# A change to a kernel

A Trainium2 kernel in raw Bass. Each change is traced through the code before it is run; then its result is given, and at the end why.

## The inputs

From the reference program:

~~~python
D_MODEL = 1024
BATCH = 1
SEQ = 256
DEPTH = 2
DEC_BATCH = 8
DEC_SEQ = 8
PAST_LEN = 1024
PAGE_SIZE = 128
N_META = 16
EPS = 1e-6
POOL_WINDOWS = (2, 4, 8, 16)
N_POOL_GROUPS = len(POOL_WINDOWS)
POOL_GROUP = D_MODEL // N_POOL_GROUPS
POOL_BUF = max(POOL_WINDOWS) - 1
N_HEADS = 16
Q_LORA = 384
KV_LORA = 256
QK_NOPE = 64
QK_ROPE = 32
V_HEAD = 64
ROPE_BASE = 10000.0
Q_BLOCK = 128
ATTN_SCALE = (QK_NOPE + QK_ROPE) ** -0.5
D_FF = 2816
N_EXPERTS = 8
TOP_K = 2
N_POOL_LAYERS = (DEPTH + 1) // 2
N_ATTN_LAYERS = DEPTH // 2
kernel_name = 'hybrid_pool_mla_moe_step'
~~~

The reference program's inputs, by name, type and shape:

~~~text
x_prompt: float32 [1, 256, 1024]
x_sample: float32 [8, 8, 1024]
cache_ckv: float32 [1, 81, 128, 256]
cache_kpe: float32 [1, 81, 128, 32]
state_pool: float32 [1, 8, 15, 1024]
page_table: int32 [8, 8]
meta_tokens: float32 [16, 1024]
g_mix: float32 [2, 1024]
g_ffn: float32 [2, 1024]
g_final: float32 [1024]
pool_w: float32 [1, 4, 256, 256]
pool_scale: float32 [1, 1024]
mla_w_in: float32 [1, 1024, 672]
mla_g_q: float32 [1, 384]
mla_g_kv: float32 [1, 256]
mla_w_uq: float32 [1, 384, 1536]
mla_w_uk: float32 [1, 256, 16, 64]
mla_w_uv: float32 [1, 256, 16, 64]
mla_w_o: float32 [1, 1024, 1024]
ffn_w_gate: float32 [1, 1024, 2816]
ffn_w_up: float32 [1, 1024, 2816]
ffn_w_down: float32 [1, 2816, 1024]
moe_w_router: float32 [1, 1024, 8]
moe_b_router: float32 [1, 8]
moe_w_gate: float32 [1, 8, 1024, 2816]
moe_w_up: float32 [1, 8, 1024, 2816]
moe_w_down: float32 [1, 8, 2816, 1024]
~~~

## The kernel

This version passes the check below. Parts that the changes do not touch are left out, as marked.

~~~python
from contextlib import ExitStack
import numpy as np
import concourse.bass as bass
from concourse import mybir
F32 = mybir.dt.float32
F32R = mybir.dt.float32r
BF16 = mybir.dt.bfloat16
I32 = mybir.dt.int32
ALU = mybir.AluOpType
ACT = mybir.ActivationFunctionType
AX = mybir.AxisListType
P = 128
D = 1024
KD = D // P
# ... lines 15 to 17 left out
T = SMP + TP
NT = 3
TT = T // NT
# ... lines 21 to 24 left out
QL, KL, NOPE, ROPE, VH = 384, 256, 64, 32, 64
# ... lines 26 to 33 left out
NE = 8
CAP = 128
MAXI = 2 * T // CAP + NE
NEG = -1e30
LOW = -3e38
CW = 256
# ... lines 40 to 69 left out
    put("iota", np.tile(np.arange(P), (P, 1)))
# ... lines 71 to 105 left out
def program(nc, a, o):
    ctx = ExitStack()
    top = [16640]
    def place(name, shape, dtype, off=None):
        n = 4 * int(np.prod(shape[1:]))
        if off is None:
            off = top[0]
            top[0] += (n + 31) // 32 * 32
        return nc.alloc_sbuf_tensor_at(name, shape, dtype, offset=off)
    X = place("X", [TT, NT, D], F32)
    H_OFF = top[0]
    HN = place("HN", [TT, NT, D], F32)
    HT_OFF = top[0]
# ... lines 119 to 121 left out
    SCR = place("SCR", [P, D], F32)
    G_OFF = top[0]
    G = [place(f"G{i}", [TT, D], F32) for i in range(3)]
    GQ = place("GQ", [TT, QL], F32)
    GKV = place("GKV", [TT, KL], F32)
    SS = place("SS", [TT, 32], F32)
    RS = place("RS", [TT, 32], F32)
    ZB = place("ZB", [1, 512], BF16)
    RPS = [place(f"RPS{i}", [P, 8], F32) for i in range(4)]
# ... lines 131 to 136 stand in the diff
    def area():
        cur = [A]
        def get(name, shape, dtype=F32, off=None):
            if off is not None:
                return place(name, shape, dtype, off)
            n = (4 * int(np.prod(shape[1:])) + 31) // 32 * 32
            t = place(name, shape, dtype, cur[0])
            cur[0] += n
            assert cur[0] <= END, (name, cur[0] - END)
            return t
        get.cur = cur
        return get
    get = area()
# ... lines 150 to 162 left out
    get = area()
    get.cur[0] = FFN_END
    ST = get("ST", [NB * BUF, D])
# ... lines 166 to 169 left out
    get = area()
# ... lines 171 to 187 left out
    KVN = get("KVN", [TT, NT, KV])
    CKT = get("CKT", [P, 2, T])
    KPT = get("KPT", [QH, T])
    PR = place("PR", [TT, NT, PROJ], F32, H_OFF)
# ... lines 192 to 199 left out
    WO = place("WO", [P, KD, D], F32, S5)
# ... lines 201 to 203 left out
    OLT = place("OLT", [P, 2, H, SMP], F32, S11)
    QR = place("QR", [TT, 4, H, HALF], F32, SCR_OFF)
    KR = place("KR", [TT, 4, HALF], F32, SCR_OFF + 2048)
    get = area()
    get.cur[0] = FFN_END
# ... lines 209 to 214 stand in the diff
    ATH = [place("ATH0", [P, 2, CAP], F32R, H_OFF + 9216), place("ATH1", [P, 2, CAP], F32R, HT_OFF + 9600)]
    ATL = [place("ATL0", [P, 2, CAP], F32R, H_OFF + 10240), get("ATL1", [P, 2, CAP], F32R)]
    YH = place("YH", [P, D], F32R, G_OFF)
    YL = place("YL", [P, D], F32R, G_OFF + 4096)
    SEL = place("SEL", [TT, NT, CAP], F32R, HT_OFF)
    G1 = place("G1", [P, T], F32, HT_OFF + 1536)
    G2 = place("G2", [P, T], F32, HT_OFF + 2880)
    W1 = place("W1", [P, T], F32, HT_OFF + 4224)
    W2 = place("W2", [P, T], F32, HT_OFF + 5568)
    SWH = place("SWH", [P, T], F32R, HT_OFF + 6912)
    SWL = place("SWL", [P, T], F32R, HT_OFF + 8256)
# ... lines 226 to 233 stand in the diff
    IE = place("IE", [1, MAXI, NE], F32, G_OFF + 1216)
    EF = place("EF", [1, MAXI], F32, G_OFF + 1664)
    DG = place("DG", [TT, TT], F32, G_OFF + 1728)
    ONE = place("ONE", [TT, P], F32, G_OFF + 2176)
    EI = get("EI", [1, MAXI], I32)
    NI = get("NI", [1, 2], I32)
    PJ = get("PJ", [P, 1])
    PS = ctx.enter_context(nc.psum_tensor("PS", [P, 8, 512], F32))
    def sem(name):
        return ctx.enter_context(nc.semaphore(name))
    def cn(name, rows=P):
        return (CP if name in dict(_WP) else CN)[0:rows, COL[name][0]:COL[name][1]]
    ident = cn("ident")
    x_in, consts_in, gains_in = sem("x_in"), sem("consts_in"), sem("gains_in")
    gain1_in, gain4_in, smallgains_in = sem("gain1_in"), sem("gain4_in"), sem("smallgains_in")
    gain3_in = sem("gain3_in")
    pool_in = sem("pool_in")
    gu_in = [sem(f"gu_in{i}") for i in range(RING_D)]
    dn_in = [sem(f"dn_in{i}") for i in range(RING_D)]
    raw_in = [sem(f"raw_in{i}") for i in range(RING)]
    unit_high, unit_low, unit_used = sem("unit_high"), sem("unit_low"), sem("unit_used")
    win_in, wuq_in, wuk_in, wuv_in, wo_in = (sem(n) for n in ("win_in", "wuq_in", "wuk_in", "wuv_in", "wo_in"))
    cache_in = [sem(f"cache_in{i}") for i in range(3)]
# ... lines 257 to 265 stand in the diff
        sem(n) for n in ("gate_mm", "silu_done", "act_made", "act_high", "act_low"))
    stored = sem("stored")
    dve_step = sem("dve_step")
    act_step = sem("act_step")
    inverse_root, inverse_root_qk = [sem(f"inverse_root{i}") for i in range(5)], sem("inverse_root_qk")
    pool_step = sem("pool_step")
# ... lines 272 to 278 left out
        link.n = n
        return link
    proj_mm, proj_out = sem("proj_mm"), sem("proj_out")
    sq_q = sem("sq_q")
    latent_ready, cq_ready = sem("latent_ready"), sem("cq_ready")
    lat_t, lat_e = sem("lat_t"), sem("lat_e")
    q_mm, q_ev, q_rot, qt_t, qt_act, qt_dve = (sem(n) for n in ("q_mm", "q_ev", "q_rot", "qt_t", "qt_act", "qt_dve"))
    k_mm, k_ev, kpe_copied, v_mm, v_ev, uk_t, uk_ev, ql_mm, ql_ev, qp_copied = (
# ... lines 287 to 301 stand in the diff
        cols = slice(c * CW, (c + 1) * CW)
        if c >= RING_D:
            sp.wait_ge(unit_used, 3 * (c - RING_D) + 2)
        for g, w in enumerate(("ffn_w_gate", "ffn_w_up")):
            sp.dma_start(PAIR[slot][:, :, g, :], a[w][0, :, cols].rearrange("(k p) f -> p k f", p=P)).then_inc(gu_in[slot], 16)
        if c >= RING_D:
            sp.wait_ge(unit_used, 3 * (c - RING_D) + 3)
        sp.dma_start(RAW[3 * slot + 2][:, :].rearrange("p (j d) -> p j d", d=D),
                     a["ffn_w_down"][0, cols, :].rearrange("(j p) d -> p j d", p=P)).then_inc(dn_in[slot], 16)
    def load_unit(sp, e, n):
        (c, u), slot = UNITS[n], n % RING
        cols, one = slice(c * CW, (c + 1) * CW), bass.ds(e, 1)
# ... lines 314 to 318 left out
        else:
            to = RAW[slot][:, :].rearrange("p (k g f) -> p k g f", g=2, f=CW)
            for g, w in enumerate(("moe_w_gate", "moe_w_up")):
                sp.dma_start(to[:, :, g, :], a[w][0, one, u * (D // 2):(u + 1) * (D // 2), cols]
# ... lines 323 to 332 left out
    def _(sp):
        sp.dma_start(X[0:SMP, 0, :], a["x_sample"].rearrange("b s d -> (b s) d")).then_inc(x_in, 16)
        sp.dma_start(X[SMP:SMP + META, 0, :], a["meta_tokens"]).then_inc(x_in, 16)
        sp.dma_start(X[SMP + META:TT, 0, :], a["x_prompt"][0, 0:TT - SMP - META, :]).then_inc(x_in, 16)
        for t in (1, 2):
            r = t * TT - SMP - META
            sp.dma_start(X[:, t, :], a["x_prompt"][0, r:r + TT, :]).then_inc(x_in, 16)
        sp.dma_start(G[0][:, :], a["g_mix"][0:1, :].partition_broadcast(TT)).then_inc(gains_in, 16)
# ... lines 341 to 343 left out
        sp.dma_start(PW[:, :, :], a["pool_w"][0].rearrange("g (c p) n -> p (g c) n", p=P)).then_inc(pool_in, 16)
        sp.dma_start(G[1][:, :], a["pool_scale"][0:1, :].partition_broadcast(TT)).then_inc(gains_in, 16)
        sp.dma_start(G[2][:, :], a["g_ffn"][0:1, :].partition_broadcast(TT)).then_inc(gains_in, 16)
        sp.dma_start(PAGES[:, :], a["page_table"].rearrange("(o b) p -> o (b p)", o=1)).then_inc(pages_in, 16)
        sp.dma_start(GQ[:, :], a["mla_g_q"][0:1, :].partition_broadcast(TT)).then_inc(smallgains_in, 16)
# ... lines 349 to 354 stand in the diff
            load_dense(sp, c, c % RING_D)
        sp.wait_ge(unit_used, NU)
        sp.dma_start(WIN[:, :, :], a["mla_w_in"][0].rearrange("(k p) n -> p k n", p=P)).then_inc(win_in, 16)
        sp.dma_start(WUQ[:, :, :], a["mla_w_uq"][0].rearrange("(k p) n -> p k n", p=P)).then_inc(wuq_in, 16)
        sp.wait_ge(x_dense, NT)
        sp.dma_start(G[2][:, :], a["g_ffn"][1:2, :].partition_broadcast(TT)).then_inc(gain3_in, 16)
# ... lines 361 to 379 left out
        sp.wait_ge(s_oc, H // 2)
        sp.wait_ge(qp_copied, 1)
        sp.dma_start(WO[:, :, :], a["mla_w_o"][0].rearrange("(k p) n -> p k n", p=P)).then_inc(wo_in, 16)
        for b in range(3, NB):
# ... lines 384 to 391 stand in the diff
        sp.dma_start(G[2][:, :], a["g_final"].rearrange("(a d) -> a d", a=1).partition_broadcast(TT)).then_inc(gain4_in, 16)
        def load_rest(e, j):
            for n in range(RING, NU):
                sp.wait_ge(unit_used, NU * (j + 1) + n - RING + 1)
# ... lines 396 to 398 left out
        with sp.Fori(0, before_last) as j:
            e = sp.value_load(EI[0:1, bass.ds(j, 1)], min_val=0, max_val=NE - 1)
            e_next = sp.value_load(EI[0:1, 1:MAXI][:, bass.ds(j, 1)], min_val=0, max_val=NE - 1)
# ... lines 402 to 405 left out
        e = sp.value_load(EI[0:1, bass.ds(before_last, 1)], min_val=0, max_val=NE - 1)
        load_rest(e, before_last)
    @block.gpsimd
    def _(pool):
        count = [0]
        def store(dst, src):
            count[0] += 16
            pool.dma_start(dst, src).then_inc(stored, 16)
# ... lines 414 to 416 left out
        def inverse_roots(i, step, width, done):
            cols = slice(i, i + step * (width - 1) + 1, step)
            steps[0] += 1
            nc.gpsimd.tensor_scalar(RS[:, cols], SS[:, cols], EPS, None, ALU.add).then_inc(pool_step, 1)
            pool.wait_ge(pool_step, steps[0])
            nc.gpsimd.tensor_tensor(RS[:, cols], RS[:, cols], NHALF[:, 0:width], ALU.pow).then_inc(done, 1)
# ... lines 423 to 459 left out
    def _(act):
        link = linker(act, act_step)
# ... lines 462 to 468 left out
        def turn_out(n, dst):
            for d in range(1, KD, 2):
                act.wait_ge(turned[n], d + 1)
                nc.scalar.copy(dst[:, d, :], PS[:, d, 0:T]).then_inc(turned_act[n], 1)
        def split_high(dst, src, n, loaded, count):
# ... lines 474 to 476 left out
            nc.scalar.copy(dst, src).then_inc(unit_high, 1)
        squares_of(0, lambda t: act.wait_ge(x_in, 16 * 5))
        for d in range(1, KD, 2):
            act.wait_ge(pool_mm, d + 1)
            nc.scalar.copy(DT[:, d, :], PS[:, d, 0:T]).then_inc(pool_act, 1)
# ... lines 482 to 484 left out
        for d in range(KD):
            act.wait_ge(turned[1], d + 1)
            nc.scalar.copy(HTH[:, d, :], PS[:, d, 0:T]).then_inc(turned_act[1], 1)
        def dense_step(c, q, fills, last):
            nxt = (c + 1) % RING_D
            for j in range(2):
# ... lines 491 to 494 left out
                nc.scalar.copy(AH[:, j, :], AF[:, :]).then_inc(act_high, 1)
# ... lines 496 to 506 left out
        for t in range(NT):
# ... lines 508 to 510 left out
            nc.scalar.copy(PR[:, t, 512:PROJ], PS[0:TT, 2 * t + 1, 0:PROJ - 512]).then_inc(proj_out, 1)
# ... lines 512 to 519 left out
        for t in range(NT):
            for i in range(2):
                act.wait_ge(q_mm, 3 * t + i + 1)
                nc.scalar.copy(Q[:, t, i * 512:(i + 1) * 512], PS[0:TT, q_bank(t, i), :]).then_inc(q_ev, 1)
        for h in range(1, H, 2):
            act.wait_ge(qt_t, h + 1)
            nc.scalar.copy(QTR[:, h, :], PS[0:QH, h % 8, 0:T]).then_inc(qt_act, 1)
        for h in range(H):
            act.wait_ge(k_mm, h + 1)
            nc.scalar.copy(KT[0:NOPE, h, :], PS[0:NOPE, h % 4, 0:TP]).then_inc(k_ev, 1)
        for h in range(H):
            for c in range(2):
                n = 2 * h + c
                if n % 4 == 3:
                    act.wait_ge(uk_t, n + 1)
                    src = PS[0:NOPE, 4 + n // 4 % 2, :].rearrange("p (i x) -> p i x", i=2)
                    nc.scalar.copy(UKT[:, h - 1:h + 1, :], src).then_inc(uk_ev, 4)
        def latent_out(b):
            act.wait_ge(d_olt, b + 1)
            nc.scalar.copy(OLT[:, :, :, b * NS:(b + 1) * NS],
                           PS[:, 2, 2 * P:4 * P].rearrange("p (c h s) -> p c h s", c=2, h=H)).then_inc(d_olc, 1)
        def cache_out(b, g):
            act.wait_ge(d_ct, 6 * b + g + 1)
            part, half = g // 2, g % 2
            lo, hi = (NOPE, QH) if part == 2 else (0, P)
            nc.scalar.copy(CT[b % 2][lo:hi, part, half * 512:half * 512 + 512], PS[lo:hi, 3 + g % 2, :]).then_inc(d_cte_act, 1)
        for g in CTE_ACT:
            cache_out(0, g)
        for u in range(NAU + 2):
# ... lines 549 to 555 left out
            if u >= 2:
                w = u - 2
                act.wait_ge(s_pt, w + 1)
                if AU[w][0] == "head":
                    nc.scalar.copy(PPT[w % 2][:, :], PS[:, 3 + w % 2, 0:384]).then_inc(s_ptc, 2)
                else:
                    nc.scalar.copy(PPT[w % 2][:, 0:256], PS[:, 3 + w % 2, 0:256]).then_inc(s_ptc, 1)
                    nc.scalar.copy(PPT[w % 2][0:16, 256:384], PS[0:16, 3 + w % 2, 256:384]).then_inc(s_ptc, 1)
        for b in range(NB):
# ... lines 565 to 567 left out
            act.wait_ge(d_nm, b + 1)
            nc.scalar.activation(PD[:, 0:PAST], PS[:, 0:2, :].rearrange("p b n -> p (b n)"), ACT.Exp, scale=SCALE,
                                 bias=DS[:, 3:4], accum_out=DS[:, 4:5]).then_inc(d_exp, 1)
            nc.scalar.activation(PD[:, PAST:PAST + NS], DM[:, :], ACT.Exp, scale=SCALE,
                                 bias=DS[:, 3:4], accum_out=DS[:, 5:6]).then_inc(d_exp, 1)
            act.wait_ge(d_pt, 3 * b + 1)
            nc.scalar.copy(PDT[:, 0:4, :].rearrange("p a q -> p (a q)"), PS[:, 5, :]).then_inc(d_ptc_act, 1)
# ... lines 575 to 579 left out
        for g in range(2):
            act.wait_ge(do_mm, g + 1)
            nc.scalar.copy(OT[:, 4 * g:4 * g + 4, 0:SMP], PS[:, g, 0:4 * SMP].rearrange("p (k t) -> p k t", k=4)).then_inc(do_ev, 1)
        squares_of(3, lambda t: act.wait_ge(x_mixed, t + 1))
        turn_out(3, HT)
        for t in range(NT):
            act.wait_ge(normed[3], t + 1)
            nc.scalar.copy(HNH[:, t, :], HN[:, t, :]).then_inc(hn_high, 1)
        act.wait_ge(r_dve, 1)
        nc.scalar.activation(RC[:, 6:8, :], RC[:, 4:6, :], ACT.Exp).then_inc(r_act, 1)
        for i in range(4):
# ... lines 591 to 607 stand in the diff
                           32 * (NU // RING * j + n // RING + 1))
            split(0)
            split(1)
            sums_out(NU * (j + 1))
            split(2)
            split(3)
            for c in range(NC):
                act.wait_ge(unit_used, NU * (j + 1) + UNITS.index((c, 1)) + 1)
                if c:
                    act.wait_ge(i_a, NC * j + c)
                nc.scalar.activation(EG[:, :], PS[:, c % 3, 0:CW], ACT.Silu).then_inc(i_sg, 1)
                if c >= 1:
                    act.wait_ge(i_t, NC * j + c)
                    nc.scalar.copy(ATH[(c - 1) % 2][:, :, :].rearrange("p k c -> p (k c)"), PS[:, 3, 0:CW]).then_inc(i_ath, 1)
                for n in splits_after(c):
                    split(n)
# ... lines 624 to 629 stand in the diff
    @block.vector
    def _(dve):
        link = linker(dve, dve_step)
        V_ = nc.vector
        link(V_.memset(ZB[:, :], 0.0))
        def norm(n, gain):
            for t in range(NT):
                i = 3 * n + t
                dve.wait_ge(inverse_root[n], t + 1)
                V_.scalar_tensor_tensor(out=HN[:, t, :], in0=X[:, t, :], scalar=RS[:, i:i + 1], in1=gain,
                                        op0=ALU.mult, op1=ALU.mult).then_inc(normed[n], 1)
        def turn_out(n, dst):
            for d in range(0, KD, 2):
                dve.wait_ge(turned[n], d + 1)
                V_.tensor_copy(dst[:, d, :], PS[:, d, 0:T]).then_inc(turned_dve[n], 1)
        def split_low(dst, src, high, n):
            dve.wait_ge(unit_high, n + 1)
            V_.tensor_tensor(dst, src, high.bitcast(F32), ALU.subtract).then_inc(unit_low, 1)
# ... lines 648 to 652 left out
        for t in range(NT):
            for half in range(2):
                dve.wait_ge(pool_y, 2 * t + half + 1)
                cols = slice(half * 512, half * 512 + 512)
                link(V_.tensor_tensor(PTMP[:, :], PS[0:TT, 2 * t + half, :], G[1][:, cols], ALU.mult))
                ins = V_.tensor_tensor(X[:, t, cols], X[:, t, cols], PTMP[:, :], ALU.add)
                if half == 0:
# ... lines 660 to 666 left out
        for d in range(KD):
            dve.wait_ge(turned_act[1], d + 1)
            V_.tensor_tensor(HTL[:, d, :], PS[:, d, 0:T], HTH[:, d, :].bitcast(F32), ALU.subtract)\
              .then_inc(turned_dve[1], 1)
        def dense_step(c, q, last):
            nxt = (c + 1) % RING_D
            for j in range(2):
# ... lines 674 to 680 left out
                V_.tensor_tensor(AF[:, :], SG[:, :], PS[:, 1, 0:T], ALU.mult).then_inc(act_made, 1)
                dve.wait_ge(act_high, tile + 1)
                V_.tensor_tensor(AL[:, j, :], AF[:, :], AH[:, j, :].bitcast(F32), ALU.subtract).then_inc(act_low, 1)
# ... lines 684 to 693 left out
        for t in range(NT):
            for half in range(2):
                cols = slice(half * 512, half * 512 + 512)
# ... lines 697 to 707 left out
        for t in range(NT):
            dve.wait_ge(inverse_root_qk, t + 1)
            dve.wait_ge(proj_out, t + 1)
            V_.scalar_tensor_tensor(out=PR[:, t, 0:QL], in0=PR[:, t, 0:QL], scalar=RS[:, 15 + t:16 + t],
                                    in1=GQ[:, :], op0=ALU.mult, op1=ALU.mult).then_inc(cq_ready, 1)
# ... lines 713 to 720 left out
            V_.tensor_tensor(KVN[:, t, KL + HALF:KV], KR[:, 2, :], KR[:, 3, :], ALU.add).then_inc(latent_ready, 1)
# ... lines 722 to 753 left out
        for i, (p0, rows) in enumerate(KB):
            for half in range(2):
                n = 2 * i + half
                dve.wait_ge(v_mm, n + 1)
                V_.tensor_copy(V[0:rows, i, half * 512:(half + 1) * 512], PS[0:rows, 6 + half, :]).then_inc(v_ev, 1)
# ... lines 759 to 763 left out
        def cache_out(b, g):
            dve.wait_ge(d_ct, 6 * b + g + 1)
            part, half = g // 2, g % 2
            lo, hi = (NOPE, QH) if part == 2 else (0, P)
            V_.tensor_copy(CT[b % 2][lo:hi, part, half * 512:half * 512 + 512], PS[lo:hi, 3 + g % 2, :]).then_inc(d_cte_dve, 1)
        for g in CTE_DVE:
            cache_out(0, g)
        for u in range(NAU + 4):
            if u < NAU:
# ... lines 773 to 780 left out
                V_.tensor_scalar(st[:, 2:2 + len(parts)], st[:, 0:len(parts)], -SCALE, None, ALU.mult).then_inc(s_nm, 1)
# ... lines 782 to 794 left out
        def latent_output(b):
            dve.wait_ge(d_o, b + 1)
            V_.tensor_scalar(OL[:, :], PS[:, 7, 0:KL], DS[:, 7:8], None, ALU.mult).then_inc(d_ol, 1)
        for b in range(NB):
            if b:
                latent_output(b - 1)
            dve.wait_ge(d_s, b + 1)
# ... lines 802 to 804 left out
            V_.tensor_scalar(DS[:, 3:4], DS[:, 2:3], -SCALE, None, ALU.mult).then_inc(d_nm, 1)
# ... lines 806 to 808 left out
            dve.wait_ge(d_exp, 2 * b + 2)
            link(V_.tensor_tensor(DS[:, 6:7], DS[:, 4:5], DS[:, 5:6], ALU.add))
            link(V_.reciprocal(DS[:, 7:8], DS[:, 6:7]))
            dve.wait_ge(d_pt, 3 * b + 2)
            V_.tensor_copy(PDT[:, 4:8, :].rearrange("p a q -> p (a q)"), PS[:, 6, :]).then_inc(d_ptc_dve, 1)
            dve.wait_ge(d_pt, 3 * b + 3)
            V_.tensor_copy(PDT[0:NS, 8, :], PS[0:NS, 2, P:2 * P]).then_inc(d_ptc_dve, 1)
# ... lines 816 to 818 left out
        for t in range(NT):
            for half in range(2):
                cols = slice(half * 512, half * 512 + 512)
                dve.wait_ge(wo_mm, 2 * t + half + 1)
# ... lines 823 to 831 left out
        for t in range(NT):
            dve.wait_ge(hn_high, t + 1)
            V_.tensor_tensor(HNL[:, t, :], HN[:, t, :], HNH[:, t, :].bitcast(F32), ALU.subtract).then_inc(hn_low, 1)
# ... lines 835 to 844 left out
        dve.wait_ge(router_in, 32)
# ... lines 846 to 854 left out
        link(V_.scalar_tensor_tensor(out=rt(4), in0=rt(3), scalar=LOW, in1=rt(1), op0=ALU.mult, op1=ALU.add))
# ... lines 856 to 860 left out
        link(V_.tensor_tensor(rc(4), rc(8), rc(10), ALU.subtract))
        V_.tensor_tensor(rc(5), rc(9), rc(10), ALU.subtract).then_inc(r_dve, 1)
        V_.tensor_tensor(rt(8), rt(3), rt(5), ALU.add).then_inc(diag_made, 1)
        dve.wait_ge(r_act, 1)
        link(V_.tensor_tensor(rc(10), rc(6), rc(7), ALU.add))
        link(V_.reciprocal(rc(11), rc(10)))
        link(V_.tensor_tensor(rc(6), rc(6), rc(11), ALU.mult))
        link(V_.tensor_tensor(rc(7), rc(7), rc(11), ALU.mult))
        dve.wait_ge(r_cnt_mm, 1)
        link(V_.tensor_copy(rt(9), PS[0:TT, 1, 0:NT * NE].rearrange("p (t e) -> p t e", t=NT)))
        link(V_.tensor_copy(TO[:, 0, :], PS[:, 2, 0:NE]))
        link(V_.tensor_scalar(TO[:, 1, :], TO[:, 0, :], 0.0, None, ALU.is_gt))
        for m in range(1, NT):
            link(V_.scalar_tensor_tensor(out=TO[:, 1, :], in0=TO[:, 0, :], scalar=float(m * CAP), in1=TO[:, 1, :],
                                         op0=ALU.is_gt, op1=ALU.add))
        link(V_.tensor_scalar(TO[:, 1, 0:1], TO[:, 1, 0:1], 1.0, None, ALU.max))
        link(V_.tensor_copy(TO[:, 2, :], TO[:, 1, :]))
        for e in range(1, NE):
            link(V_.tensor_tensor(TO[:, 2, e:e + 1], TO[:, 2, e:e + 1], TO[:, 2, e - 1:e], ALU.add))
        link(V_.tensor_tensor(TO[:, 3, :], TO[:, 2, :], TO[:, 1, :], ALU.subtract))
        V_.tensor_scalar(NI[0:1, 1:2], TO[0:1, 2, NE - 1:NE], -1.0, None, ALU.add)
        V_.tensor_copy(NI[0:1, 0:1], TO[0:1, 2, NE - 1:NE]).then_inc(items_known, 1)
        link(V_.tensor_tensor(IE[:, :, :], CN[0:1, COL["items"][0]:COL["items"][1]].unsqueeze(2).to_broadcast([1, MAXI, NE]),
                              TO[0:1, 2:3, :].to_broadcast([1, MAXI, NE]), ALU.is_ge))
        link(V_.tensor_reduce(EF[:, :], IE[:, :, :], AX.X, ALU.add))
        V_.tensor_scalar(EI[:, :], EF[:, :], float(NE - 1), None, ALU.min).then_inc(items_known, 1)
        link(V_.tensor_scalar(TO[:, 4, :], TO[:, 3, :], float(CAP), None, ALU.mult))
        link(V_.tensor_tensor(rt(9), rt(9), TO[0:TT, 4:5, :].to_broadcast([TT, NT, NE]), ALU.add))
        for i, hot in ((8, 3), (9, 5)):
            link(V_.tensor_tensor(rt(6), rt(9), rt(hot), ALU.mult))
            link(V_.tensor_reduce(rc(i), rt(6), AX.X, ALU.add))
        for i, c in enumerate((8, 9, 6, 7)):
            for t in range(NT):
                n = NT * i + t
                if n:
                    dve.wait_ge(r_cnt_mm, 1 + n)
# ... lines 897 to 940 stand in the diff
                split_low(LOW_[n % RING][:, :], RAW[n % RING][:, :], UH[n % HIGH][:, :], NU * (j + 1) + n)
            split(0)
            split(1)
            sums_low(j)
            split(2)
            split(3)
            for c in range(NC):
                dve.wait_ge(i_sg, NC * j + c + 1)
                if c:
                    dve.wait_ge(i_t, NC * j + c)
# ... lines 951 to 970 stand in the diff
    def _(pe):
        mm = nc.tensor.matmul
        def turn(n):
            for d in range(KD):
                for t in range(NT):
                    if d == 0:
                        pe.wait_ge(normed[n], t + 1)
                    ins = nc.tensor.transpose(PS[:, d, t * TT:(t + 1) * TT], HN[:, t, d * P:(d + 1) * P],
                                              ident[0:TT, 0:TT])
                ins.then_inc(turned[n], 1)
        def three(out, wh, wl, xh, xl, start, stop):
            mm(out, wh, xh, start=start, stop=False, skip_group_check=True)
            mm(out, wh, xl, start=False, stop=False, skip_group_check=True)
            return mm(out, wl, xh, start=False, stop=stop, skip_group_check=True)
# ... lines 985 to 987 left out
        pm = [cn("pm0", TT).rearrange("p (g t) -> p g t", g=4), cn("pm1", TT).rearrange("p (g t) -> p g t", g=4)]
        tail = cn("ptail", TT).rearrange("p (g t) -> p g t", g=4)
        state = cn("pstate", NB * BUF).rearrange("p (g t) -> p g t", g=4)
        for d in range(KD):
            g, cols = d // 2, slice(d * P, (d + 1) * P)
            for t in range(NT):
                mm(PS[:, d, t * TT:(t + 1) * TT], HN[:, t, cols], pm[min(t, 1)][:, g, :], start=(t == 0), stop=False,
                   skip_group_check=True)
            for t in range(NT - 1):
                mm(PS[:, d, (t + 1) * TT:(t + 1) * TT + 16], HN[:, t, cols], tail[:, g, :], start=False, stop=False,
                   skip_group_check=True)
            mm(PS[:, d, 0:SMP], ST[:, cols], state[:, g, :], start=False, stop=True,
               skip_group_check=True).then_inc(pool_mm, 1)
        pe.wait_ge(pool_act, KD // 2)
        pe.wait_ge(pool_dve, KD // 2)
        for t in range(NT):
            for half in range(2):
                for gg in range(2):
                    g = 2 * half + gg
# ... lines 1007 to 1011 left out
        pe.wait_ge(turned_act[1], KD)
        pe.wait_ge(turned_dve[1], KD)
# ... lines 1014 to 1016 left out
        def dense_step(c, q):
# ... lines 1018 to 1028 left out
            for j in range(2):
                pe.wait_ge(act_low, 2 * q + j + 1)
                for t in range(NT):
                    for n in range(2):
                        cols = slice(j * D + n * 512, j * D + n * 512 + 512)
# ... lines 1034 to 1043 left out
        pe.wait_ge(turned_act[2], KD // 2)
        pe.wait_ge(turned_dve[2], KD // 2)
# ... lines 1046 to 1054 left out
        for n in range(6):
            rows = QH if n == 5 else P
            for t in range(NT):
                src = PR[:, t, n * P:(n + 1) * P] if n < 3 else KVN[:, t, (n - 3) * P:(n - 2) * P] if n < 5 \
# ... lines 1059 to 1100 left out
        for n in range(2 * H):
# ... lines 1102 to 1104 left out
            nc.tensor.transpose(PS[0:NOPE, 4 + n // 4 % 2, (n % 4) * P:(n % 4 + 1) * P],
                                WUK[:, c, h * NOPE:(h + 1) * NOPE], ident).then_inc(uk_t, 1)
# ... lines 1107 to 1115 left out
        def turn_cache(b, g):
            part, half = g // 2, g % 2
# ... lines 1118 to 1128 left out
            ins.then_inc(d_ct, 1)
# ... lines 1130 to 1134 left out
        pe.wait_ge(d_cte_dve, 3)
        pe.wait_ge(d_cte_act, 3)
# ... lines 1137 to 1182 left out
        def latent_turn(b):
            pe.wait_ge(d_ol, b + 1)
            for c in range(2):
                ins = nc.tensor.transpose(PS[:, 2, (2 + c) * P:(3 + c) * P], OL[:, c * P:(c + 1) * P], ident)
            ins.then_inc(d_olt, 1)
        for b in range(NB):
            pe.wait_ge(d_cte_act, 3 * b + 3)
            pe.wait_ge(d_cte_dve, 3 * b + 3)
            for n in range(3):
                width = 512 if n < 2 else NS
                if n == 2 and b >= 2:
                    pe.wait_ge(d_olc, b - 1)
# ... lines 1195 to 1199 left out
            ins.then_inc(d_s, 1)
# ... lines 1201 to 1205 left out
            pe.wait_ge(d_exp, 2 * b + 2)
            for n in range(2):
# ... lines 1208 to 1210 left out
                ins.then_inc(d_pt, 1)
            nc.tensor.transpose(PS[0:NS, 2, P:2 * P], PD[:, PAST:PAST + NS], ident).then_inc(d_pt, 1)
# ... lines 1213 to 1215 left out
            pe.wait_ge(d_ptc_act, b + 1)
            pe.wait_ge(d_ptc_dve, 2 * b + 2)
# ... lines 1218 to 1221 left out
            mm(PS[:, 7, 0:KL], PDT[0:NS, NPG, :], KNEW[:, b, :], start=False, stop=True).then_inc(d_o, 1)
        pe.wait_ge(d_olc, NB - 1)
        latent_turn(NB - 1)
        pe.wait_ge(d_olc, NB)
        for h in range(H):
            lo = h % 2 * VH
            for c in range(2):
                ins = mm(PS[lo:lo + VH, h // 8, (h // 2 % 4) * SMP:(h // 2 % 4 + 1) * SMP],
                         WUV[:, c, h * VH:(h + 1) * VH], OLT[:, c, h, :], start=(c == 0), stop=(c == 1),
                         skip_group_check=True)
# ... lines 1232 to 1235 left out
        for t in range(NT):
            for half in range(2):
                for k in range(KD):
                    ins = mm(PS[0:TT, 2 + 2 * t + half, :], OT[:, k, t * TT:(t + 1) * TT],
                             WO[:, k, half * 512:(half + 1) * 512], start=(k == 0), stop=(k == KD - 1))
# ... lines 1241 to 1243 left out
        pe.wait_ge(turned_act[3], KD // 2)
        pe.wait_ge(turned_dve[3], KD // 2)
        pe.wait_ge(router_in, 32)
        for t in range(NT):
            for k in range(KD):
                ins = mm(PS[0:TT, 0, t * NE:(t + 1) * NE], HT[:, k, t * TT:(t + 1) * TT], WR[:, k, :],
# ... lines 1250 to 1252 left out
        for t in range(NT):
            for s in range(t + 1):
                mm(PS[0:TT, 1, t * NE:(t + 1) * NE], ONE[:, 0:TT] if s < t else cn("upper", TT), RT[:, 8, s, :],
                   start=(s == 0), stop=(s == t))
        for s in range(NT):
            ins = mm(PS[:, 2, 0:NE], ONE[:, :], RT[:, 8, s, :], start=(s == 0), stop=(s == NT - 1))
        ins.then_inc(r_cnt_mm, 1)
        for i in range(4):
            for t in range(NT):
                pe.wait_ge(diag_made, 2 + NT * i + t)
# ... lines 1263 to 1287 stand in the diff
        n_items = pe.value_load(NI[0:1, 0:1], min_val=1, max_val=MAXI)
# ... lines 1289 to 1294 stand in the diff
                    n = UNITS.index((c, u))
                    pe.wait_ge(unit_low, NU * (j + 1) + n + 1)
                    for k in range(KD // 2):
                        kk = u * KD // 2 + k
                        cols = slice(k * 2 * CW, (k + 1) * 2 * CW)
                        ins = three(PS[:, c % 3, :], XH[:, kk, :], XL[:, kk, :], UH[n % HIGH][:, cols],
                                    LOW_[n % RING][:, cols], kk == 0, kk == KD - 1)
                    ins.then_inc(unit_used, 1)
            def turn_act(c):
                pe.wait_ge(i_a, NC * j + c + 1)
                if c:
                    pe.wait_ge(i_atl, NC * j + c)
                for i in range(CW // P):
                    ins = nc.tensor.transpose(PS[:, 3, i * P:(i + 1) * P], EA[:, i * P:(i + 1) * P], ident)
                ins.then_inc(i_t, 1)
            def down(c):
                n = UNITS.index((c, 2))
                pe.wait_ge(i_atl, NC * j + c + 1)
                pe.wait_ge(unit_low, NU * (j + 1) + n + 1)
                for i in range(CW // P):
                    for h in range(2):
                        cols = slice(i * D + h * 512, i * D + h * 512 + 512)
# ... lines 1317 to 1337 stand in the diff
CTE_ACT, CTE_DVE = (0, 1, 5), (2, 3, 4)
def splits_after(c):
# ... lines 1340 to 1347 stand in the diff
        "g_mix", "g_ffn", "g_final", "pool_w", "pool_scale",
        "mla_w_in", "mla_g_q", "mla_g_kv", "mla_w_uq", "mla_w_uk", "mla_w_uv", "mla_w_o",
        "ffn_w_gate", "ffn_w_up", "ffn_w_down",
        "moe_w_router", "moe_b_router", "moe_w_gate", "moe_w_up", "moe_w_down"]
_OUTS = [("y_prompt", (1, SEQ, D)), ("y_sample", (NB, NS, D)),
         ("ckv_prompt", (1, 1, TP, KL)), ("kpe_prompt", (1, 1, TP, ROPE)), ("pool_prompt", (1, 1, BUF, D)),
         ("ckv_sample", (1, NB, NS, KL)), ("kpe_sample", (1, NB, NS, ROPE)), ("pool_sample", (1, NB, BUF, D))]
# ... lines 1355 to 1369 left out
~~~

## The check

Each version is built for the chip and then run in the instruction-level simulator with its race detector on. The run must end, and the outputs must be finite and agree with the reference within bounds. A version can fail by a data race, a semaphore race, a deadlock, NaN or inf, wrong values, a read of memory that it has not written, or a refusal by the build. The simulator fills memory that was never written with NaN and refuses most reads of bytes that still belong to an earlier tile.

## Change 1, to the kernel above

~~~diff
--- before.py
+++ after.py
@@ -131,6 +131,8 @@
     DS = place("DS", [P, 8], F32)
     DM = place("DM", [P, NS], F32)
     PAGES = place("PAGES", [1, NB * NPG], I32)
+    WR = place("WR", [P, KD, NE], F32)
+    BR = place("BR", [TT, NE], F32)
     NHALF = place("NHALF", [TT, 2], F32)
     A = top[0]
     END = nc.sbuf_usable_end
@@ -209,6 +211,7 @@
     HNH = get("HNH", [TT, NT, D], F32R)
     HNL = get("HNL", [TT, NT, D], F32R)
     EG = get("EG", [P, 256])
+    XN = get("XN", [P, D])
     XH = place("XH", [P, KD, CAP], F32R, H_OFF)
     XL = place("XL", [P, KD, CAP], F32R, H_OFF + 4096)
     EA = place("EA", [P, 256], F32, H_OFF + 8192)
@@ -226,8 +229,6 @@
     T1 = place("T1", [P, T], F32, SCR_OFF)
     T2 = place("T2", [P, T], F32, SCR_OFF + 1344)
     TS = place("TS", [TT, CAP], F32, SCR_OFF + 2688)
-    WR = get("WR", [P, KD, NE])
-    BR = get("BR", [TT, NE])
     RT = place("RT", [TT, 10, NT, NE], F32, G_OFF)
     RC = get("RC", [TT, 12, NT])
     TO = place("TO", [P, 6, NE], F32, G_OFF + 1024)
@@ -257,9 +258,9 @@
     pages_in, knew_in, router_in = sem("pages_in"), sem("knew_in"), sem("router_in")
     squares = [sem(f"squares{i}") for i in range(5)]
     normed = [sem(f"normed{i}") for i in range(5)]
-    turned = [sem(f"turned{i}") for i in range(4)]
-    turned_act = [sem(f"turned_act{i}") for i in range(4)]
-    turned_dve = [sem(f"turned_dve{i}") for i in range(4)]
+    turned = {i: sem(f"turned{i}") for i in (1, 2, 3)}
+    turned_act = {i: sem(f"turned_act{i}") for i in (1, 2, 3)}
+    turned_dve = {i: sem(f"turned_dve{i}") for i in (1, 2, 3)}
     pool_mm, pool_act, pool_dve, pool_y, pool_out = (sem(n) for n in ("pool_mm", "pool_act", "pool_dve", "pool_y", "pool_out"))
     x_pooled, x_dense, x_mixed, x_added = (sem(n) for n in ("x_pooled", "x_dense", "x_mixed", "x_added"))
     gate_mm, silu_done, act_made, act_high, act_low = (
@@ -287,15 +288,15 @@
         sem(n) for n in ("k_mm", "k_ev", "kpe_copied", "v_mm", "v_ev", "uk_t", "uk_ev", "ql_mm", "ql_ev", "qp_copied"))
     s_mm, s_nm, s_exp, s_norm, s_pt, s_ptc, s_o, s_oc = (
         sem(n) for n in ("s_mm", "s_nm", "s_exp", "s_norm", "s_pt", "s_ptc", "s_o", "s_oc"))
-    d_ct, d_cte_act, d_cte_dve, d_s, d_nm, d_exp, d_rs, d_pt, d_ptc_act, d_ptc_dve, d_o, d_ol, d_olt, d_olc = (
-        sem(n) for n in ("d_ct", "d_cte_act", "d_cte_dve", "d_s", "d_nm", "d_exp", "d_rs", "d_pt", "d_ptc_act",
+    d_ct, d_cte_act, d_cte_dve, d_s, d_nm, d_exp, d_pt, d_ptc_act, d_ptc_dve, d_o, d_ol, d_olt, d_olc = (
+        sem(n) for n in ("d_ct", "d_cte_act", "d_cte_dve", "d_s", "d_nm", "d_exp", "d_pt", "d_ptc_act",
                          "d_ptc_dve", "d_o", "d_ol", "d_olt", "d_olc"))
     do_mm, do_ev, wo_mm = sem("do_mm"), sem("do_ev"), sem("wo_mm")
     r_mm, r_cnt_mm, r_dve, r_act, r_bce, items_known = (
         sem(n) for n in ("r_mm", "r_cnt_mm", "r_dve", "r_act", "r_bce", "items_known"))
     hn_high, hn_low = sem("hn_high"), sem("hn_low")
-    i_sel, i_g, i_x, i_sg, i_a, i_t, i_ath, i_atl, i_yh, i_yl, i_sw, i_o = (
-        sem(n) for n in ("i_sel", "i_g", "i_x", "i_sg", "i_a", "i_t", "i_ath", "i_atl", "i_yh", "i_yl", "i_sw", "i_o"))
+    i_sel, i_g, i_n, i_xt, i_xh, i_xl, i_sg, i_a, i_t, i_ath, i_atl, i_yh, i_yl, i_sw, i_o = (
+        sem(n) for n in ("i_sel", "i_g", "i_n", "i_xt", "i_xh", "i_xl", "i_sg", "i_a", "i_t", "i_ath", "i_atl", "i_yh", "i_yl", "i_sw", "i_o"))
     item_step = sem("item_step")
     diag_made = sem("diag_made")
     def load_dense(sp, c, slot):
@@ -349,6 +350,8 @@
         sp.dma_start(GKV[:, :], a["mla_g_kv"][0:1, :].partition_broadcast(TT)).then_inc(smallgains_in, 16)
         for c in range(RING_D):
             load_dense(sp, c, c)
+        sp.dma_start(WR[:, :, :], a["moe_w_router"][0].rearrange("(k p) n -> p k n", p=P)).then_inc(router_in, 16)
+        sp.dma_start(BR[:, :], a["moe_b_router"][0:1, :].partition_broadcast(TT)).then_inc(router_in, 16)
         sp.wait_ge(x_pooled, NT)
         sp.dma_start(G[0][:, :], a["g_mix"][1:2, :].partition_broadcast(TT)).then_inc(gain1_in, 16)
         for c in range(RING_D, NC):
@@ -384,8 +387,6 @@
             sp.wait_ge(d_o, b - 2)
             load_cache(b)
         sp.wait_ge(wo_mm, 2 * NT)
-        sp.dma_start(WR[:, :, :], a["moe_w_router"][0].rearrange("(k p) n -> p k n", p=P)).then_inc(router_in, 16)
-        sp.dma_start(BR[:, :], a["moe_b_router"][0:1, :].partition_broadcast(TT)).then_inc(router_in, 16)
         for n in range(RING):
             load_unit(sp, 0, n)
         sp.wait_ge(normed[3], NT)
@@ -591,17 +592,20 @@
             act.wait_ge(r_cnt_mm, 1 + NT * (i + 1))
             nc.scalar.copy((G1, G2, W1, W2)[i][:, :], PS[:, 4 + i, 0:T]).then_inc(r_bce, 1)
         def tokens_in(m):
+            for half in range(2):
+                act.wait_ge(i_g, 2 * m + half + 1)
+                nc.scalar.copy(XN[:, half * 512:(half + 1) * 512], PS[:, 6 + half, :]).then_inc(i_n, 1)
+        def tokens_high(m):
             for g in range(2):
-                for part, dst in ((0, XH), (1, XL)):
-                    act.wait_ge(i_g, 4 * m + 2 * g + part + 1)
-                    nc.scalar.copy(dst[:, 4 * g:4 * g + 4, :].rearrange("p k c -> p (k c)"),
-                                   PS[:, gather_bank(g, part), :]).then_inc(i_x, 1)
+                act.wait_ge(i_xt, 2 * m + g + 1)
+                nc.scalar.copy(XH[:, 4 * g:4 * g + 4, :].rearrange("p k c -> p (k c)"), PS[:, turned_bank(g), :]).then_inc(i_xh, 1)
         def sums_out(used):
             act.wait_ge(unit_used, used)
             nc.scalar.copy(YH[:, :], PS[:, 4:6, :].rearrange("p b n -> p (b n)")).then_inc(i_yh, 1)
         act.wait_ge(items_known, 2)
         n_items = act.value_load(NI[0:1, 0:1], min_val=1, max_val=MAXI)
         tokens_in(0)
+        tokens_high(0)
         with act.Fori(0, n_items) as j:
             def split(n):
                 split_high(UH[n % HIGH][:, :], RAW[n % RING][:, :], NU * (j + 1) + n, raw_in[n % RING],
@@ -624,6 +628,7 @@
             tokens_in(j + 1)
             act.wait_ge(i_t, NC * j + NC)
             nc.scalar.copy(ATH[(NC - 1) % 2][:, :, :].rearrange("p k c -> p (k c)"), PS[:, 3, 0:CW]).then_inc(i_ath, 1)
+            tokens_high(j + 1)
         sums_out(NU * (n_items + 1))
         act.wait_ge(x_added, (n_items + 1) * (2 * NT))
         squares_of(4, lambda t: None)
@@ -897,44 +902,54 @@
                 V_.tensor_scalar(DG[:, :], ident[0:TT, 0:TT], RC[:, c, t:t + 1], None, ALU.mult).then_inc(diag_made, 1)
         dve.wait_ge(r_bce, 4)
         link(V_.tensor_copy(PJ[:, :], cn("part")))
-        def select(lk, m):
-            for t in range(NT):
-                if not (isinstance(m, int) and t == 0):
-                    dve.wait_ge(i_sel, NT * m + t)
-                lk(V_.tensor_scalar(TS[:, :], cn("iota", TT), RC[:, 8, t:t + 1], None, ALU.is_equal))
-                V_.scalar_tensor_tensor(out=SEL[:, t, :], in0=cn("iota", TT), scalar=RC[:, 9, t:t + 1], in1=TS[:, :],
-                                        op0=ALU.is_equal, op1=ALU.add).then_inc(i_sel, 1)
-            dve.wait_ge(i_sel, NT * m + NT)
-            lk(V_.tensor_scalar(RC[:, 8:10, :], RC[:, 8:10, :], -float(CAP), None, ALU.add))
-        def way_back(lk):
-            lk(V_.scalar_tensor_tensor(out=T1[:, :], in0=G1[:, :], scalar=PJ[:, :], in1=W1[:, :],
-                                       op0=ALU.is_equal, op1=ALU.mult))
-            lk(V_.scalar_tensor_tensor(out=T2[:, :], in0=G2[:, :], scalar=PJ[:, :], in1=W2[:, :],
-                                       op0=ALU.is_equal, op1=ALU.mult))
-            lk(V_.tensor_scalar(PJ[:, :], PJ[:, :], float(CAP), None, ALU.add))
-            lk(V_.tensor_tensor(T1[:, :], T1[:, :], T2[:, :], ALU.add))
-            lk(V_.tensor_copy(SWH[:, :], T1[:, :]))
-            V_.tensor_tensor(SWL[:, :], T1[:, :], SWH[:, :].bitcast(F32), ALU.subtract).then_inc(i_sw, 1)
+        def select(lk, m, t):
+            if not (isinstance(m, int) and t == 0):
+                dve.wait_ge(i_sel, NT * m + t)
+            lk(V_.tensor_scalar(TS[:, :], cn("iota", TT), RC[:, 8, t:t + 1], None, ALU.is_equal))
+            V_.scalar_tensor_tensor(out=SEL[:, t, :], in0=cn("iota", TT), scalar=RC[:, 9, t:t + 1], in1=TS[:, :],
+                                    op0=ALU.is_equal, op1=ALU.add).then_inc(i_sel, 1)
+            if t == NT - 1:
+                dve.wait_ge(i_sel, NT * m + NT)
+                lk(V_.tensor_scalar(RC[:, 8:10, :], RC[:, 8:10, :], -float(CAP), None, ALU.add))
+        def way_back(lk, step):
+            if step == 0:
+                lk(V_.scalar_tensor_tensor(out=T1[:, :], in0=G1[:, :], scalar=PJ[:, :], in1=W1[:, :],
+                                           op0=ALU.is_equal, op1=ALU.mult))
+                lk(V_.scalar_tensor_tensor(out=T2[:, :], in0=G2[:, :], scalar=PJ[:, :], in1=W2[:, :],
+                                           op0=ALU.is_equal, op1=ALU.mult))
+            elif step == 1:
+                lk(V_.tensor_scalar(PJ[:, :], PJ[:, :], float(CAP), None, ALU.add))
+                lk(V_.tensor_tensor(T1[:, :], T1[:, :], T2[:, :], ALU.add))
+            else:
+                lk(V_.tensor_copy(SWH[:, :], T1[:, :]))
+                V_.tensor_tensor(SWL[:, :], T1[:, :], SWH[:, :].bitcast(F32), ALU.subtract).then_inc(i_sw, 1)
+        def tokens_low(m):
+            for g in range(2):
+                dve.wait_ge(i_xh, 2 * m + g + 1)
+                V_.tensor_tensor(XL[:, 4 * g:4 * g + 4, :].rearrange("p k c -> p (k c)"), PS[:, turned_bank(g), :],
+                                 XH[:, 4 * g:4 * g + 4, :].rearrange("p k c -> p (k c)").bitcast(F32),
+                                 ALU.subtract).then_inc(i_xl, 1)
         def sums_low(m):
             dve.wait_ge(i_yh, m + 1)
             V_.tensor_tensor(YL[:, :], PS[:, 4:6, :].rearrange("p b n -> p (b n)"), YH[:, :].bitcast(F32),
                              ALU.subtract).then_inc(i_yl, 1)
-        def add_outputs(m):
-            for t in range(NT):
-                for half in range(2):
-                    n = 2 * t + half
-                    cols = slice(half * 512, half * 512 + 512)
-                    dve.wait_ge(i_o, 6 * m + n + 1)
-                    V_.tensor_tensor(X[:, t, cols], X[:, t, cols], PS[0:TT, out_bank(n), :], ALU.add).then_inc(x_added, 1)
+        def add_outputs(m, t):
+            for half in range(2):
+                n = 2 * t + half
+                cols = slice(half * 512, half * 512 + 512)
+                dve.wait_ge(i_o, 6 * m + n + 1)
+                V_.tensor_tensor(X[:, t, cols], X[:, t, cols], PS[0:TT, out_bank(n), :], ALU.add).then_inc(x_added, 1)
         def act_low_part(c, j):
             dve.wait_ge(i_ath, NC * j + c + 1)
             V_.tensor_tensor(ATL[c % 2][:, :, :].rearrange("p k c -> p (k c)"), PS[:, 3, 0:CW],
                              ATH[c % 2][:, :, :].rearrange("p k c -> p (k c)").bitcast(F32), ALU.subtract).then_inc(i_atl, 1)
-        select(link, 0)
+        for t in range(NT):
+            select(link, 0, t)
         V_.tensor_scalar(SWH[:, :], W1[:, :], 0.0, None, ALU.mult)
         V_.tensor_scalar(SWL[:, :], W1[:, :], 0.0, None, ALU.mult).then_inc(i_sw, 1)
         dve.wait_ge(items_known, 2)
         n_items = dve.value_load(NI[0:1, 0:1], min_val=1, max_val=MAXI)
+        tokens_low(0)
         with dve.Fori(0, n_items) as j:
             ilink = linker(dve, item_step, j * (NT + 6))
             def split(n):
@@ -951,20 +966,24 @@
                 V_.tensor_tensor(EA[:, :], EG[:, :], PS[:, c % 3, CW:2 * CW], ALU.mult).then_inc(i_a, 1)
                 if c >= 1:
                     act_low_part(c - 1, j)
-                if c == 1:
-                    add_outputs(j)
                 for n in splits_after(c):
                     split(n)
-                if c == 4:
-                    dve.wait_ge(x_added, 6 * j + 6)
-                    way_back(ilink)
-                if c == 6:
-                    dve.wait_ge(i_g, 4 * j + 4)
-                    select(ilink, j + 1)
+                if 1 <= c <= 3:
+                    add_outputs(j, c - 1)
+                if 4 <= c <= 6:
+                    if c == 4:
+                        dve.wait_ge(x_added, 6 * j + 6)
+                    way_back(ilink, c - 4)
+                if 7 <= c <= 9:
+                    if c == 7:
+                        dve.wait_ge(i_g, 2 * j + 2)
+                    select(ilink, j + 1, c - 7)
             act_low_part(NC - 1, j)
+            tokens_low(j + 1)
             assert ilink.n[0] == NT + 6
         sums_low(n_items)
-        add_outputs(n_items)
+        for t in range(NT):
+            add_outputs(n_items, t)
         dve.wait_ge(gain4_in, 16)
         norm(4, G[2][:, :])
     @block.tensor
@@ -1263,25 +1282,30 @@
                 mm(PS[:, 4 + i, t * TT:(t + 1) * TT], ONE[:, :], DG[:, :], start=True, stop=True).then_inc(r_cnt_mm, 1)
         def gather(m):
             pe.wait_ge(i_sel, NT * m + NT)
+            for half in range(2):
+                for t in range(NT):
+                    for src in (HNH, HNL):
+                        ins = mm(PS[:, 6 + half, :], SEL[:, t, :], src[:, t, half * 512:(half + 1) * 512],
+                                 start=(t == 0 and src is HNH), stop=(t == NT - 1 and src is HNL))
+                ins.then_inc(i_g, 1)
+        def turn_tokens(m):
             for g in range(2):
-                for part, src in ((0, HNH), (1, HNL)):
-                    for d in range(4):
-                        for t in range(NT):
-                            ins = mm(PS[:, gather_bank(g, part), d * CAP:(d + 1) * CAP],
-                                     src[:, t, (4 * g + d) * P:(4 * g + d + 1) * P], SEL[:, t, :],
-                                     start=(t == 0), stop=(t == NT - 1), skip_group_check=True)
-                    ins.then_inc(i_g, 1)
-        def send_back(m):
-            pe.wait_ge(i_yl, m + 1)
-            pe.wait_ge(i_sw, m + 1)
-            for t in range(NT):
-                for half in range(2):
-                    n = 2 * t + half
-                    if n >= 2:
-                        pe.wait_ge(x_added, 6 * m + n - 1)
-                    cols = slice(half * 512, half * 512 + 512)
-                    three(PS[0:TT, out_bank(n), :], SWH[:, t * TT:(t + 1) * TT], SWL[:, t * TT:(t + 1) * TT],
-                          YH[:, cols], YL[:, cols], True, True).then_inc(i_o, 1)
+                pe.wait_ge(i_n, 2 * m + g + 1)
+                for d in range(4):
+                    ins = nc.tensor.transpose(PS[:, turned_bank(g), d * CAP:(d + 1) * CAP],
+                                              XN[:, (4 * g + d) * P:(4 * g + d + 1) * P], ident)
+                ins.then_inc(i_xt, 1)
+        def send_back(m, t):
+            if t == 0:
+                pe.wait_ge(i_yl, m + 1)
+                pe.wait_ge(i_sw, m + 1)
+            for half in range(2):
+                n = 2 * t + half
+                if n >= 2:
+                    pe.wait_ge(x_added, 6 * m + n - 1)
+                cols = slice(half * 512, half * 512 + 512)
+                three(PS[0:TT, out_bank(n), :], SWH[:, t * TT:(t + 1) * TT], SWL[:, t * TT:(t + 1) * TT],
+                      YH[:, cols], YL[:, cols], True, True).then_inc(i_o, 1)
         pe.wait_ge(r_bce, 4)
         pe.wait_ge(hn_low, NT)
         pe.wait_ge(items_known, 2)
@@ -1289,6 +1313,7 @@
         for n in range(2):
             mm(PS[:, 4 + n, :], ZB[0:1, 0:P], ZB[0:1, 0:512], start=True, stop=True, skip_group_check=True)
         gather(0)
+        turn_tokens(0)
         with pe.Fori(0, n_items) as j:
             def gate_up(c):
                 for u in range(2):
@@ -1317,21 +1342,23 @@
                         ins = three(PS[:, 4 + h, :], ATH[c % 2][:, i, :], ATL[c % 2][:, i, :], UH[n % HIGH][:, cols],
                                     LOW_[n % RING][:, cols], c == 0 and i == 0, c == NC - 1 and i == CW // P - 1)
                 ins.then_inc(unit_used, 1)
-            pe.wait_ge(i_x, 4 * j + 4)
+            pe.wait_ge(i_xl, 2 * j + 2)
             for c in range(NC):
                 gate_up(c)
                 if c >= 1:
                     turn_act(c - 1)
-                if c == 1:
-                    send_back(j)
+                if 1 <= c <= NT:
+                    send_back(j, c - 1)
                 if c >= 2:
                     down(c - 2)
             pe.wait_ge(x_added, 6 * j + 6)
             gather(j + 1)
             turn_act(NC - 1)
             down(NC - 2)
+            turn_tokens(j + 1)
             down(NC - 1)
-        send_back(n_items)
+        for t in range(NT):
+            send_back(n_items, t)
     ctx.close()
 def q_bank(t, i):
     return (3 * t + i) % 8
@@ -1340,8 +1367,8 @@
     def last(c):
         return min(UNITS.index((c, 1)) + 2, NU - 1)
     return range(last(c) + 1, (last(c + 1) if c < NC - 1 else NU - 1) + 1)
-def gather_bank(g, part):
-    return ((6, 7), (2, 0))[g][part]
+def turned_bank(g):
+    return (2, 0)[g]
 def out_bank(n):
     return 6 + n % 2
 _INS = ["x_prompt", "x_sample", "cache_ckv", "cache_kpe", "state_pool", "page_table", "meta_tokens",
~~~

### Trace

1. Hunks in order.
- `WR`, `BR` become permanent places before `NHALF`; their `get` lines go. `A` rises by 256 + 32 = 288 bytes.
- `XN` [P, 1024] F32 (4096 bytes) is added in the routing area after `EG`.
- `turned*` become dicts with keys 1..3; `d_rs` goes; `i_x` becomes `i_n, i_xt, i_xh, i_xl`.
- The router DMAs move from after `wo_mm` to after the first dense loads.
- ACT: `tokens_in` copies banks 6, 7 to `XN`; `tokens_high` copies turned banks to `XH`.
- DVE: `select`, `way_back`, `add_outputs` are cut into steps; `tokens_low` makes `XL`.
- PE: `gather` swaps operands into banks 6, 7; `turn_tokens` transposes `XN` into banks 2, 0; `send_back` is spread over c = 1..3.
- `turned_bank` replaces `gather_bank`.

2. Names and semaphores. Five semaphores go (three with index 0, `d_rs`, `i_x`) and four come, so the count falls by one. Every printed `turned` index is 1, 2 or 3, and no printed line uses `d_rs`. Lines 565-567, 806-808 and 1201-1205 are left out, so a hidden use cannot be excluded.

3. Space. Each area shifts by 288, and the routing area grows by 4096 − 288 net. `FFN_END` and the sizes before it are left out, so no total can be formed.

4. Early router load. Does anything alias `WR`/`BR` while they wait? They come from `top`, below `A`, without an explicit offset, so no area covers them. PE and DVE both still wait `router_in, 32`, the full count of two DMAs. Closed.

5. Operands of the new gather. `SEL[:, t, :]` is [112, 128] and `src` is [112, 512], both F32R; the output is [128, 512] fp32, exactly one bank. One group per bank: start at t = 0 with HNH, stop at t = 2 with HNL, six matmuls. The output's rows are token slots, all 128 written, so `XN` is full. The transposes take F32 `XN` and the F32 identity into 128-column pieces of an fp32 bank. `XN` holds HNH + HNL of one selected row; after transposing, `XH` is the rounded part and `XL` is PSUM minus `XH`. `three` then gets the same layout [P, kk, CAP]: d runs 4g + d, matching `kk`. Values hold.

6. Banks 6, 7. `gather(0)` follows `pe.wait_ge(r_bce, 4)`, so the routing broadcasts have been read. For trip j, `gather(j+1)` follows `x_added, 6 * j + 6`, so all outputs have been added. The next use is `send_back(j+1, 0)`, whose n = 0, 1 carry no bank wait. Can it overrun ACT's copy to `XN`? `turn_tokens(j+1)` on PE first waits `i_n` ≥ 2(j+1)+2, both copies. The order holds, including `send_back(n_items, 0)` after the loop.

7. Banks 2, 0. NC = 2816/256 = 11; c = 8 uses bank 2, c = 9 bank 0, c = 10 bank 1. Before `turn_tokens(j+1)`, PE passed `turn_act(9)` and `turn_act(10)`, whose `i_a` waits cover DVE's reads for c = 8, 9, 10; DVE's `i_sg` wait covers ACT's. The next `gate_up(0)` writes bank 0 after `i_xl` ≥ 2(j+1)+2: the first trip needs 2 (from `tokens_low(0)`), the second 4. ACT and DVE share a turned bank only in sequence, through `i_xh`. The Trainium skill (PSUM) states that two engines may not touch one bank and quadrant together; here none do.

8. `XN`, `XH`, `XL` reuse. `tokens_in(j+1)` rewrites `XN` after ACT itself waited `i_xt` in `tokens_high(j)`, hence after those transposes. `tokens_high(j+1)` rewrites `XH` after `i_xt` counts that PE raises after all of trip j's `gate_up` matmuls; matmuls complete in program order (Trainium skill, TensorE). `XL` follows through `i_xh`. DVE's own read of `XH` in `tokens_low(j)` precedes via `i_xl`, the PE, `unit_used` and ACT. The first writes alias HN, whose readers finished before `hn_low` and `hn_high`, ahead of `gather(0)`.

9. End of the kernel. `tokens_low(n_items)` writes `XL`, and `norm(4)` writes HN over it; nobody waits that last `i_xl`. Both are DVE instructions. Between them lie the `x_added` increments, ACT's wait `(n_items + 1) * 6`, the root, and `dve.wait_ge(inverse_root[n], ...)`. The Trainium skill describes the VectorE queue as strict FIFO, and the later adds' completions stand behind the `XL` write. The chain closes it.

10. DVE steps and counts. `way_back` links 2 + 2 + 1 = 5 and `select` 3 + 1 = 4, total 9 = NT + 6, matching the assert and the base. `select(j+1)` at c = 7..9 starts after `i_g, 2 * j + 2`, so `gather(j)` has read SEL; t = 1 waits `i_sel` at NT·m + 1 before TS is rewritten. SWH is rewritten at c = 6, after `x_added 6j+6`. T1, T2 and TS sit at 0, 1344 and 2688, apart.

11. Deadlock: `add_outputs` now comes after the splits. PE at c = 1 runs `send_back(j, 0)` with no `x_added` wait; DVE at c = 1 does its splits, then raises 6j+1, 6j+2. PE at c = 2 waits exactly those for n = 2, 3, then does `down(0)`. DVE at c = 2 may, through its splits, wait for units used by `down(0)`, which needs only the c = 1 adds. PE at c = 3 waits 6j+3, 6j+4, raised at DVE c = 2, and `gate_up(3)`, `turn_act(2)` need no add. Could a c = 1 split need a unit used after the c = 2 `send_back`? `UNITS` and `HIGH` are left out; if units follow PE order, that split ends at the unit after (2, 1), (0, 2) being the first `down` unit, so a needed freed unit lies at least HIGH back, at or before `gate_up(2)` for any HIGH of at least 2. No cycle shows.

12. Deadlock at the tail. PE: `gather(j+1)` needs `i_sel` from DVE c = 9, then `turn_act(10)`, `down(9)`, `turn_tokens` (needs `i_n`), `down(10)` (needs `i_atl` 11). ACT: `tokens_in`, `i_t` 11, ATH, `tokens_high`. DVE: `act_low_part(10)`, `tokens_low`. Each wait points at work already earlier on its producer. Before the loop: gather, `XN`, turn, high, low is likewise linear.

13. `send_back` spread. YH/YL are read through c = 3; the next `sums_out` needs the whole trip. Banks 4, 5 restart at `down(0)`, c = 2, after `i_yl` was awaited at c = 1. Ordered.

14. Weighing. No printed line yields a fault. The residual risks are the unseen space total, old contents under `XN`, and hidden uses of removed names. The riskiest new access is `send_back`'s unwaited write of banks 6, 7 after the gather, closed by `pe.wait_ge(i_n, 2 * m + g + 1)` in `turn_tokens`. The forecast is a pass.

Verdict before the run: it passes the check (chance of passing: 83 in 100).

### Result

The version passed the check.

## Why change 1 passed

A near version failed with a data race:

~~~text
RaceCondition: Single-core race (core 0)
WRITE(WR_171) without proper synchronization with prior op READ(KVN_122) that updates stored to 112, but this WRITE only waited on stored >= 0. Both are SDMA packets (numbered per (queue, engine) ring, over the whole run, in the order their producers registered them): prior is packets on SWDGE queue 0 (qPoolDynamic) engines 0,1,2,3,4,5,6,7,8,9,10,11,12,13,14,15 (#23 on engine 0); current is packets on HWDGE queue of SP (qSPDynamicHW) engines 0,1,2,3,4,5,6,7,8,9,10,11,12,13,14,15 (#191 on engine 0): different DMA queues, and nothing but a waited semaphore orders packets across queues. Remedy: w [cut]
[cut]
~~~

From that version to this one:

~~~diff
--- before.py
+++ after.py
@@ -132,4 +132,6 @@
     DM = place("DM", [P, NS], F32)
     PAGES = place("PAGES", [1, NB * NPG], I32)
+    WR = place("WR", [P, KD, NE], F32)
+    BR = place("BR", [TT, NE], F32)
     NHALF = place("NHALF", [TT, 2], F32)
     A = top[0]
@@ -228,6 +230,4 @@
     T2 = place("T2", [P, T], F32, SCR_OFF + 1344)
     TS = place("TS", [TT, CAP], F32, SCR_OFF + 2688)
-    WR = get("WR", [P, KD, NE])
-    BR = get("BR", [TT, NE])
     RT = place("RT", [TT, 10, NT, NE], F32, G_OFF)
     RC = get("RC", [TT, 12, NT])
@@ -351,4 +351,6 @@
         for c in range(RING_D):
             load_dense(sp, c, c)
+        sp.dma_start(WR[:, :, :], a["moe_w_router"][0].rearrange("(k p) n -> p k n", p=P)).then_inc(router_in, 16)
+        sp.dma_start(BR[:, :], a["moe_b_router"][0:1, :].partition_broadcast(TT)).then_inc(router_in, 16)
         sp.wait_ge(x_pooled, NT)
         sp.dma_start(G[0][:, :], a["g_mix"][1:2, :].partition_broadcast(TT)).then_inc(gain1_in, 16)
@@ -386,6 +388,4 @@
             load_cache(b)
         sp.wait_ge(wo_mm, 2 * NT)
-        sp.dma_start(WR[:, :, :], a["moe_w_router"][0].rearrange("(k p) n -> p k n", p=P)).then_inc(router_in, 16)
-        sp.dma_start(BR[:, :], a["moe_b_router"][0:1, :].partition_broadcast(TT)).then_inc(router_in, 16)
         for n in range(RING):
             load_unit(sp, 0, n)
~~~

The place closest to breaking is the router load after `XN` joined the routing area. In the near version `WR` and `BR` still came from `get`, behind `XN = get("XN", [P, D])`, so 4096 bytes pushed them further along. The message gives the pair: SP's load into `WR_171` against the Pool queue's store that reads `KVN_122`. That load stood behind `sp.wait_ge(wo_mm, 2 * NT)`, and the SP queue had waited on `stored >= 0` where 112 was needed, seven stores of 16.

Here `WR = place("WR", [P, KD, NE], F32)` takes its offset from `top` before `A = top[0]`, so no area covers those bytes. The early DMAs then have nothing old to overwrite, and `router_in, 32` still holds both consumers.

In the kernel before the change the same late load was safe by distance. `KVN` is 3 × 288 × 4 = 3456 bytes per partition. An overlap after a 4096-byte push means `WR` earlier ended at least 385 bytes below `KVN`.

The deciding rule comes from the message: only a waited semaphore orders packets across queues. The DMA page agrees that placement on an engine or queue gives no order. The exact offsets are left out. The pass says nothing final about the chip.

The trace in hindsight. The forecast was right. Step 4 decided it: `WR` and `BR` lie below `A`, so "no area covers them". It did not see that `XN` would otherwise have pushed `WR` onto `KVN` under an unfinished store; step 14 kept only the vague "old contents under `XN`".

Step 11 is false in one count: "that split ends at the unit after (2, 1)". `last(2)` is `UNITS.index((2, 1)) + 2`, so it ends two units after. Its bound on HIGH survives, since two back from there is (2, 1) itself.

Steps 2, 3 and 11 rested on left-out lines (`d_rs` uses, the space total, `UNITS` and `HIGH`). The result settles these for this run. Which later `get` buffers touch `KVN`, such as `RC`, is not shown.

To carry over. When a new buffer is inserted into an overlaid area, recompute where each later `get` buffer lands, and check that a DMA filling one waits for the stores still reading the older tensor there, since DMA queues do not order each other.
